# A change to a kernel

A Trainium2 kernel in raw Bass. Each change is traced through the code before it is run; then its result is given, and at the end why.

## The inputs

From the reference program:

~~~python
D_MODEL = 2048
BATCH = 1
SEQ = 256
DEPTH = 1
GRID_W = 64
CTX_LEN = 256
EPS = 1e-6
MLA_HEADS = 8
MLA_NOPE = 128
MLA_ROPE = 64
MLA_V = 128
MLA_Q_RANK = 512
MLA_KV_RANK = 512
MLA_SCALE = (MLA_NOPE + MLA_ROPE) ** -0.5
ROPE_BASE = 10000.0
NA_HEADS = 4
NA_HEAD_DIM = 128
NA_KH = 8
NA_KW = 16
NA_SCALE = NA_HEAD_DIM ** -0.5
FN_GROUPS = 4
FN_CH = 128
MLA_WIDTH = MLA_HEADS * MLA_V
NA_WIDTH = NA_HEADS * NA_HEAD_DIM
FN_WIDTH = FN_GROUPS * FN_CH
MIX_WIDTH = MLA_WIDTH + NA_WIDTH + FN_WIDTH
IN_SPLITS = (MLA_Q_RANK, MLA_KV_RANK, MLA_ROPE, NA_WIDTH, NA_WIDTH, NA_WIDTH, FN_WIDTH)
IN_COLS = sum(IN_SPLITS)
D_FF = 5632
CONV_W = 3
Q_BLOCK = 128
HEAD_DIM = 64
A_Q_HEADS = 16
A_KV_HEADS = 4
A_GROUP = A_Q_HEADS // A_KV_HEADS
WINDOW = 128
B_HEADS = 16
BLOCK = 128
D_FF_2 = ((8 * D_MODEL // 3 + 255) // 256) * 256
A_Q_W = A_Q_HEADS * HEAD_DIM
A_KV_W = A_KV_HEADS * HEAD_DIM
B_W = B_HEADS * HEAD_DIM
IN_WIDTH = sum(IN_SPLITS_2)
_drawn_inputs = setup_inputs
def setup_inputs(seed=0):
    out = dict(first_inputs(seed))
    for name, value in second_inputs(seed + 1).items():
        if name != "x":
            out[name + "_2"] = value
    return out
def setup_inputs(seed=0):
    import zlib
    import numpy as np
    out = dict(_drawn_inputs(seed))
    spreads = {}
    factors = {'g_attn': 7.577,
     'g_ffn': 3.292,
     'g_q': 8.0,
     'g_kv': 8.0,
     'na_rpb': 8.0,
     'conv_b': 4.058,
     'norm_mix_g_2': 5.144,
     'sink_logits_2': 17.777,
     'norm_ffn_g_2': 4.065,
     'norm_final_g_2': 7.653}
    for name, (base, spread) in spreads.items():
        noise = np.random.default_rng([zlib.crc32(name.encode()), seed]).standard_normal(out[name].shape)
        drawn = base * np.exp(spread * noise) if base else spread * noise
        out[name] = __import__('jax').numpy.asarray(drawn.astype(out[name].dtype))
    for name, factor in factors.items():
        out[name] = (out[name] * factor).astype(out[name].dtype)
    return out
~~~

## The kernel

This version passes the check below. Parts that the changes do not touch are left out, as marked.

~~~python
from contextlib import ExitStack
import numpy as np
import concourse.bass as bass
from concourse import mybir
F32 = mybir.dt.float32
F32R = mybir.dt.float32r
ALU = mybir.AluOpType
ACT = mybir.ActivationFunctionType
AX_X = mybir.AxisListType.X
P = 128
D = 2048
T = 256
KT = D // P
FF = 5632
FT = FF // P
# ... lines 16 to 19 left out
DEEP = 4
CH = 1024
GW = 512
# ... lines 23 to 30 left out
MLA_H, NOPE, ROPE, VD, RANK = 8, 128, 64, 128, 512
RT = RANK // P
MLA_SCALE = (NOPE + ROPE) ** -0.5
NA_H, NA_ROWS, GRID_W, NA_KH, NA_KW = 4, 4, 64, 8, 16
NA_SCALE = 128 ** -0.5
FN_G = 4
HEADS = MLA_H + NA_H
# ... lines 38 to 44 left out
for _name, _n in (("b_first", 4 * KT), ("b_late", 4 * KT), ("g_attn", KT), ("g_ffn", KT),
                  ("g_q", RT), ("g_kv", RT), ("conv_w", 3 * 2 * FT), ("conv_b", 2 * FT),
# ... lines 47 to 55 left out
for _s, _n in (("kn", CPG), ("vn", CPG), ("uqn", 4), ("uqr", 2), ("ukn", 4), ("ukv", 4), ("f", CPG), ("qn", CPG),
               ("out", 4 * CPG), ("up", 22 * CPG), ("down", 2 * FT),
               ("qa", 2 * CPG), ("kva", CPG), ("qkb", 4 * CPG), ("vb", 2 * CPG), ("gates", 4 * KT),
               ("bra", 16), ("brb", 16), ("out2", 4 * CPG), ("up2", 22 * CPG), ("down2", 2 * FT)):
# ... lines 60 to 65 left out
for _s, _per in (("kn", 2), ("vn", 2), ("ukn", 2), ("ukv", 2), ("qn", 2), ("f", 2)):
    for _i in range(2 if _s == "kn" else 0, sum(q[0] == _s for q in CHUNKS)):
        EXTRA[AT[(_s, _i)]] = _per + (_s == "vn" and 1 <= _i <= 4)
# ... lines 69 to 86 left out
    for _ in range(EXTRA.get(_c, 0)):
# ... lines 88 to 90 left out
PLACE = [_p % (RR + DEEP) if _p < N_DEEP else (_p - N_DEEP) % RR for _p in range(len(SEQ))]
# ... lines 92 to 105 left out
OM_HI_STEP = {12: 0, 14: 2, 15: 1, 18: 3}
OM_LO_STEP = {12: 0, 14: 2, 18: 3}
OM_ORDER = {0: 1, 2: 2, 1: 3, 3: 4}
SUMS = {}
N_SUMS = 0
for _s, _n in (("out", 12), ("up", 88), ("down", 16), ("qa", 8), ("kva", 2), ("qkb", 16),
               ("gates", 2 * KT), ("bra", 16), ("out2", 16), ("up2", 88), ("down2", 16)):
# ... lines 113 to 118 stand in the diff
ROWS = {}
N_ROWS = 0
for _s, _n in (("kva", 2), ("vb", 4)):
    ROWS[_s] = N_ROWS
    N_ROWS += _n
NORM = {}
_t = 0
# ... lines 126 to 128 left out
def host_tables():
# ... lines 130 to 135 left out
    for half, where in enumerate((pos // GRID_W, pos % GRID_W)):
        for i in range(n):
            a, b = half * 2 * n + i, half * 2 * n + n + i
# ... lines 139 to 169 left out
def two_blocks(nc, stream, cvec_d, c_bc_d, vecs_d, xc_d, x_d, rpb, w_fnet, base_tab, rope_tab, dft_tab, na_mask,
               stick_tab, dist_tab, g_bc_d, out_d):
    ctx = ExitStack()
    with ctx:
        def sem(name):
            return ctx.enter_context(nc.semaphore(name))
        top = [-(-nc.sbuf_base // 32) * 32]
        def place(name, shape, dt=F32, at=None):
            size = 4 * int(np.prod(shape[1:]))
            if at is None:
                at = top[0]
                top[0] += -(-size // 32) * 32
            assert at + size <= nc.sbuf_usable_end, (name, at + size - nc.sbuf_usable_end)
            return nc.alloc_sbuf_tensor_at(name, shape, dt, offset=at), at
        K1 = 1024
        raw, _ = place("raw", [P, RR, CH])
        first_mod, _ = place("first_mod", [P, KT, 4])
        first_gain, _ = place("first_gain", [P, KT, 2])
        hi, _ = place("hi", [P, R, CH], F32R)
        lo, _ = place("lo", [P, R, CH], F32R)
        x, home = place("x", [P, KT, T])
        tmp, tmp_at = place("tmp", [P, 4, T])
        base, _ = place("base", [P, 2 * P + 3])
        ident, ones, pick, eps0 = base[:, 0:P], base[:, P:2 * P], base[:, 2 * P:2 * P + 2], base[:, 2 * P + 2:2 * P + 3]
        vecs, _ = place("vecs", [P, NV])
        cvec, _ = place("cvec", [P, 2, KT])
        csil, csil_at = place("csil", [P, KT, QUAD])
        mrows, _ = place("mrows", [P, 2, 2 * P])
        late_part, _ = place("late_part", [P, 4 * KT, 2])
        late, _ = place("late", [P, 4 * KT])
        ffn_gain, _ = place("ffn_gain", [P, KT])
        mix_gain, _ = place("mix_gain", [P, KT])
        mask, _ = place("mask", [P, GRID_W])
        std, std_at = place("std", [P, T])
        rinv, _ = place("rinv", [P, 2, T])
        small, _ = place("small", [P, 8 * 24])
        rope, rope_at = place("rope", [P, 2 * T + P])
        cos, sin, rot = rope[:, 0:T], rope[:, T:2 * T], rope[:, 2 * T:2 * T + P]
        top[0] += (32 - top[0]) % 128
# ... lines 209 to 248 stand in the diff
        va, _ = place("va", [P, 2, A_KV * HD], at=reg + 10 * K1)
        qkb, _ = place("qkb", [P, 2 * PAIRS, T], at=reg + 12 * K1)
        vb, _ = place("vb", [P, 2, B_H * HD], at=reg + 28 * K1)
        gates, _ = place("gates", [P, 2 * KT, T], at=reg + 36 * K1)
        W3 = 3 * P
        sa, _ = place("sa", [P, 2, 2, W3], at=reg + 68 * K1)
        saT, _ = place("saT", [P, 2, 2, W3], at=reg + 74 * K1)
        sp_, _ = place("sp_", [P, 2, 2, W3], at=reg + 80 * K1)
        sp_lo, _ = place("sp_lo", [P, 2, 2, W3], F32R, reg + 80 * K1)
        sp_hi, _ = place("sp_hi", [P, 2, W3], F32R, csil_at)
        tri_ones, _ = place("tri_ones", [P, 2 * P], F32R, csil_at + 3 * K1)
        zb, _ = place("zb", [P, 3, 2, W3], at=reg + 86 * K1)
        lnb, _ = place("lnb", [P, 2, W3], at=tmp_at)
# ... lines 262 to 271 stand in the diff
        def vec(name, i=0, n=1):
            o = VEC[name][0] + i
            return vecs[:, o:o + n]
        def half(bank, i):
            return ps[:, bank, i * T:(i + 1) * T]
        def by_two(v):
            return v.rearrange("p (s t) -> p s t", s=2)
        def o2_of(kt):
            return oq[:, kt] if kt < 4 else pair[:, kt]
        def o2_pair(t, part):
            return oq[:, 2 * t:2 * t + 2, part, :] if t < 2 else pair[:, 2 * t:2 * t + 2, part, :]
# ... lines 283 to 289 stand in the diff
        s_dft, s_bias, s_tables2 = sem("dft_landed"), sem("bias_landed"), sem("tables2_landed")
        x_again, stored = sem("x_again"), sem("stored")
        hi_ready, lo_ready, weights_used, extra_used = sem("hi_ready"), sem("lo_ready"), sem("weights_used"), sem("extra_used")
        silu_c, c_ready, mod_used = sem("silu_c"), sem("c_ready"), sem("mod_used")
        sqx_pool = sem("sqx_pool")
        sqx_piece, sqx_added, sqx_sum, stdx, rinvx = sem("sqx_piece"), sem("sqx_added"), sem("sqx_sum"), sem("stdx"), sem("rinvx")
        mod_rows, mod_turned, mod_ready, gain_ready = sem("mod_rows"), sem("mod_turned"), sem("mod_ready"), sem("gain_ready")
# ... lines 297 to 303 left out
        rope_hi, qr_moved = sem("rope_hi"), sem("qr_moved")
        kn_copied, vn_copied = sem("kn_copied"), sem("vn_copied")
        uq_copied, uk_copied, v_copied = sem("uq_copied"), sem("uk_copied"), sem("v_copied")
# ... lines 307 to 340 left out
        def sqx_slot(kt):
# ... lines 342 to 344 left out
            return sqx_cbc[:, i - 6] if i < 10 else (sq_acc[:, 1], sq_slot[:, 0], sq_slot[:, 1])[i - 10]
        def raw_of(p):
            return raw[:, PLACE[p], :] if PLACE[p] < RR else raw_deep[:, PLACE[p] - RR, :]
        def split_view(part, c, k, n):
            return part[:, c % R, 0:k * n].rearrange("p (k n) -> p k n", k=k)
        def split_hi(e, a, b):
            for c in range(a, min(b, N_CHUNKS)):
# ... lines 352 to 355 left out
                if CHUNKS[c][0] == "kr":
                    src = raw_of(p)[:, 0:CH // 2].rearrange("p (k n) -> p k n", n=ROPE)
                    dst = hi[:, c % R, :].rearrange("p (k j n) -> p k j n", j=2, n=ROPE)
                    e.activation(dst[:, :, 0], src, ACT.Copy)
                    e.activation(dst[:, :, 1], src, ACT.Copy).then_inc(hi_ready, 1)
                else:
                    e.activation(hi[:, c % R, :], raw_of(p), ACT.Copy).then_inc(hi_ready, 1)
        def split_lo(e, a, b):
            for c in range(a, min(b, N_CHUNKS)):
                p = POS[("weights", c)]
                e.wait_ge(hi_ready, c + 1)
                if CHUNKS[c][0] == "kr":
                    src = raw_of(p)[:, 0:CH // 2].rearrange("p (k n) -> p k n", n=ROPE)
# ... lines 369 to 377 left out
        def late_dot(e, i):
# ... lines 379 to 382 left out
            e.tensor_tensor_reduce(out=raw_of(p), in0=raw_of(p), in1=c_bc[:, (i % 2) * CH:(i % 2 + 1) * CH], scale=1.0,
# ... lines 384 to 424 left out
        def by_column(e, c, banks, act, kt0):
            e.wait_ge(lo_ready, c + 2)
            for m in range(4):
                for k in range(4):
                    ch = c + k // 2
                    r = features(e, banks[m], split_view(hi, ch, 2, GW)[:, k % 2, tok(m)],
                                 split_view(lo, ch, 2, GW)[:, k % 2, tok(m)], act(kt0 + k), False, k == 3)
# ... lines 432 to 434 left out
        def columns(tile, tt, q, n=1):
            return tile[:, tt, q * GW:(q + n) * GW]
# ... lines 437 to 439 left out
        def _(e):
            e.dma_start(cvec[:], cvec_d).then_inc(s_c_base, 16)
            e.dma_start(base[:], base_tab).then_inc(s_c_base, 16)
            def load(p):
# ... lines 444 to 451 left out
                if SEQ[p][0] == "weights" and CHUNKS[SEQ[p][1]][0] == "kr":
                    e.dma_start(raw_of(p)[:, 0:CH // 2], stream[p, :, 0:CH // 2]).then_inc(landed[PLACE[p]], 16)
                else:
                    e.dma_start(raw_of(p), stream[p]).then_inc(landed[PLACE[p]], 16)
            for i in range(4):
                e.dma_start(xc[:, 4 * i:4 * i + 4], xc_d[:, 4 * i:4 * i + 4]).then_inc(s_xc[i], 16)
# ... lines 458 to 463 left out
            e.dma_start(c_bc[:], c_bc_d).then_inc(s_cbc_rope, 16)
# ... lines 465 to 467 left out
            def store(tt, q, n):
                e.dma_start(out_d[tt * P:(tt + 1) * P, q * GW:(q + n) * GW], columns(out_sb, tt, q, n)).then_inc(stored, 16)
# ... lines 470 to 480 left out
        def square(e, n, src, scale=None):
            if n >= 2:
                e.wait_ge(sq_added, n - 1)
            if scale is None:
                e.activation(sq_slot[:, n % 2], src, ACT.Square).then_inc(sq_piece, 1)
            else:
                e.activation(sq_slot[:, n % 2, 0], src[:, 0], ACT.Square, scale=scale[:, 0:1])
                e.activation(sq_slot[:, n % 2, 1], src[:, 1], ACT.Square, scale=scale[:, 1:2]).then_inc(sq_piece, 1)
        def add_square(e, n, acc, first, apart=1):
            e.wait_ge(sq_piece, n + 1)
            if first:
                e.tensor_copy(acc, sq_slot[:, n % 2]).then_inc(sq_added, 1)
            else:
                e.wait_ge(sq_added, n + 1 - apart)
                e.tensor_tensor(acc, acc, sq_slot[:, n % 2], ALU.add).then_inc(sq_added, 1)
# ... lines 496 to 500 left out
        def root(e, name):
# ... lines 502 to 505 left out
            e.activation(std[:], ps[:, STAT[name], 0:T], ACT.Sqrt, bias=vec("eps"), scale=1.0 / (n * P))\
                .then_inc(std_ready, 1)
        def inv_rms(e, name, slot=0):
            idx = NORM[name][2]
            e.wait_ge(std_ready, idx + 1)
            e.reciprocal(rinv[:, slot, :], std[:]).then_inc(rinv_ready, 1)
            e.wait_ge(rinv_ready, idx + 1)
        def norm_scale(e, name, t, src, g, slot=0, out=None):
            if out is None:
                out = tmp[:, t % 4, :]
            e.scalar_tensor_tensor(out=out, in0=src, scalar=g, in1=rinv[:, slot, :], op0=ALU.mult, op1=ALU.mult)\
# ... lines 517 to 528 left out
        def norm_hi_part(e, name, shift=None):
            for t in range(KT):
# ... lines 531 to 534 left out
                e.activation(pair[:, t, 0, :], tmp[:, t % 4, :], ACT.Copy if shift is None else ACT.Identity, bias=b)\
# ... lines 536 to 559 left out
        def gained_hi(e, name, t):
            e.activation(pair[:, t, 0, :], x[:, t, :], ACT.Copy, scale=GAIN[name](t)).then_inc(norm_hi, 1)
# ... lines 562 to 571 left out
        def _(e):
            e.memset(csil[:], 0.0).then_inc(zeroed, 1)
            for j, kt in enumerate(POOL_SQ):
                e.wait_ge(s_xc[kt // 4], 16)
                e.tensor_tensor(tmp[:, 2 * (j > 0):2 * (j > 0) + 2, :], xc[:, kt], xc[:, kt], ALU.mult).then_inc(sqx_pool, 1)
# ... lines 577 to 581 left out
            for kt in range(KT):
                if kt >= 2:
                    e.wait_ge(xc_lo, kt - 1)
                e.tensor_tensor(tmp[:, 2 * (kt % 2):2 * (kt % 2) + 2, :], xc[:, kt], rinv[:], ALU.mult)\
                    .then_inc(xc_scaled, 1)
            e.wait_ge(c_sq, 2)
            e.tensor_tensor(sq_acc[:, 0], sq_slot[:, 0], sq_slot[:, 1], ALU.add).then_inc(c_added, 1)
            for m in range(1, RT):
                e.wait_ge(c_sq, 2 + m + 1)
                e.wait_ge(c_added, m)
                e.tensor_tensor(sq_acc[:, 1], sq_acc[:, 1], sq_slot[:, (m - 1) % 2], ALU.add).then_inc(c_added, 1)
        @block.scalar
        def _(e):
# ... lines 595 to 598 left out
            def rows(kt):
# ... lines 600 to 602 left out
                e.activation(mrows[:, kt % 2, :], ps[:, 6, 0:2 * P], ACT.Copy).then_inc(mod_rows, 1)
            def first_hi(kt):
# ... lines 605 to 607 left out
                for v in range(2):
                    e.activation(t[:, v, :], t[:, v, :], ACT.Identity, bias=first_mod[:, kt, 2 + v:3 + v],
                                 scale=first_gain[:, kt, v:v + 1]).then_inc(xc_mod, 1)
                e.wait_ge(xc_mod, 2 * kt + 2)
                e.activation(both[:, kt, 0], t, ACT.Copy).then_inc(xc_hi, 1)
            for kt in ACT_SQ:
                e.wait_ge(s_xc[kt // 4], 16)
                e.activation(sqx_slot(kt), xc[:, kt], ACT.Square).then_inc(sqx_piece, 1)
            e.wait_ge(sqx_sum, 1)
            e.activation(rinv[:].rearrange("p s t -> p (s t)"), ps[:, 5, :], ACT.Sqrt, bias=eps0, scale=1.0 / D)\
# ... lines 618 to 625 left out
            to = BASE["kn"] + 2
# ... lines 627 to 629 left out
            for b in range(2):
                e.activation(sq_slot[:, b], by_two(ps[:, b, :]), ACT.Square).then_inc(c_sq, 1)
                for i in range(2):
                    e.activation(cqn[:, 2 * b + i, 0, :], half(b, i), ACT.Copy, scale=vec("g_q", 2 * b + i))\
                        .then_inc(cq_hi, 1)
            for m in range(RT):
# ... lines 636 to 639 left out
                dst = sq_acc[:, 1] if m == 0 else sq_slot[:, (m - 1) % 2]
                e.activation(dst, by_two(ps[:, 2 + m, :]), ACT.Square).then_inc(c_sq, 1)
                e.activation(ckvn[:, m, 0, :], ps[:, 2 + m, :], ACT.Copy, scale=vec("g_kv", m)).then_inc(ckv_hi, 1)
# ... lines 643 to 648 left out
            e.activation(tmp[:, 0, :], half(6, 0), ACT.Copy).then_inc(kr_copied, 1)
            e.activation(tmp[:, 3, :], half(6, 1), ACT.Copy).then_inc(kr_copied, 1)
            e.wait_ge(s_cbc_rope, 32)
            e.activation(c_bc[:], c_bc[:], ACT.Silu).then_inc(c_ready, 1)
            e.preload_act_table_set("sqrt_and_others")
            at = upto(at, "kn", CPG - 1)
            e.wait_ge(weights_used, BASE["kn"] + CPG)
            for m in range(4):
                e.activation(kn[:, m], by_two(ps[:, (7, 0, 1, 2)[m], :]), ACT.Copy).then_inc(kn_copied, 1)
            at = upto(at, "vn", 5)
            e.wait_ge(c_stat, 1)
            e.activation(std[:], half(7, 0), ACT.Sqrt, bias=vec("eps"), scale=1.0 / RANK).then_inc(c_std, 1)
            e.wait_ge(c_stat, 2)
            e.activation(rinv[:].rearrange("p s t -> p (s t)"), ps[:, 0, :], ACT.Sqrt, bias=vec("eps"),
                         scale=1.0 / RANK).then_inc(c_std, 1)
            e.wait_ge(c_stat, 3)
            e.activation(small[:, 160:164], ps[:, 1, 0:4], ACT.Sqrt, bias=vec("eps"), scale=1.0 / RANK)\
                .then_inc(c_std, 1)
            e.wait_ge(kr_roped, 1)
            e.activation(khigh[:], tmp[:, 2:4, :], ACT.Copy).then_inc(rope_hi, 1)
            at = upto(at, "vn", CPG - 1)
            e.wait_ge(weights_used, BASE["vn"] + CPG)
            for tt in range(4):
                e.activation(vn[:, tt, :], ps[:, 3 + tt, :], ACT.Copy).then_inc(vn_copied, 1)
            for r in range(NA_ROWS):
                a0 = NA_KH - 1 - r
                src = rpb[:, :, a0:a0 + NA_ROWS, :].rearrange("w h a c -> w h (a c)")
                e.dma_start(bias[(r % 2) * GRID_W:(r % 2 + 1) * GRID_W, :, r // 2, :], src).then_inc(s_bias, 16)
# ... lines 677 to 679 left out
            e.activation(qeven[0:ROPE], qrope[0:ROPE], ACT.Copy).then_inc(rope_hi, 1)
            e.activation(qodd[ROPE:P], qrope[ROPE:P], ACT.Copy).then_inc(rope_hi, 1)
            at = upto(at, "ukv", 2)
            e.wait_ge(q_roped, 4)
            e.dma_start(qeven[ROPE:P].bitcast(F32), qrope_lo[0:ROPE].bitcast(F32)).then_inc(qr_moved, 16)
            e.dma_start(qodd[0:ROPE].bitcast(F32), qrope_lo[ROPE:P].bitcast(F32)).then_inc(qr_moved, 16)
            for gg in range(2):
                e.wait_ge(weights_used, BASE["ukv"] + 2 * (gg + 1))
# ... lines 688 to 695 stand in the diff
            e.dma_start(dft_c[:], dft_tab[:, 4 * T:4 * T + 2 * P]).then_inc(s_dft, 16)
            e.wait_ge(q_roped, 2)
            e.dma_start(dft[:], dft_tab[:, 0:4 * T]).then_inc(s_dft, 16)
            e.dma_start(wfn[:], w_fnet.rearrange("g c d -> c g d")).then_inc(s_dft, 16)
            N = 2 * HEADS
            for n in range(N + 2):
                h, t = n // 2, n % 2
                if n == 2 * CPG:
                    e.wait_ge(weights_used, BASE["qn"] + CPG)
                    e.activation(qn[:, 0:2, :], by_two(ps[:, 1, :]), ACT.Copy).then_inc(qn_copied, 1)
                    e.activation(qn[:, 2:4, :], by_two(ps[:, 2, :]), ACT.Copy).then_inc(qn_copied, 1)
                if n < N:
# ... lines 708 to 710 left out
                    src = ps[:, 3 + n % 3, :] if h < MLA_H else prob[:, h % 2, t, :]
                    e.activation(prob[:, h % 2, t, :], src, ACT.Exp, bias=small[:, 24 + n:25 + n],
                                 scale=MLA_SCALE if h < MLA_H else 1.0,
                                 accum_out=small[:, 48 + n:49 + n]).then_inc(exps, 1)
                if n in OM_HI_STEP:
                    c = OM_HI_STEP[n]
                    e.wait_ge(weights_used, BASE["qn"] + 4)
                    e.wait_ge(o_raw, 2 * c + 2)
                    e.activation(pair[:, 2 * c:2 * c + 2, 0, :], qnope[:, 2 * c:2 * c + 2, :], ACT.Copy).then_inc(om_hi, 1)
                if n == 17:
                    e.wait_ge(fn_copied, 2)
                    for c in (0, 2):
                        e.activation(pair[:, HEADS + c:HEADS + c + 2, 0, :], of_raw[:, c:c + 2, :], ACT.Copy).then_inc(of_hi, 1)
                if n < CPG:
                    at = upto(at, "f", n + 1)
                elif n < 2 * CPG:
                    at = upto(at, "qn", n - CPG + 1)
                elif n in OUT_STEP:
                    at = upto(at, "out", OUT_STEP[n] + 1)
                if n in (9, 10, 11, 12):
                    e.wait_ge(uv_done, n - 8)
                    e.activation(uv[:, n - 9, :], ps[:, 7, :], ACT.Copy).then_inc(uv_copied, 1)
                if n in (15, 16):
                    e.wait_ge(fn_done, n - 14)
                    e.activation(of_raw[:, 2 * (n - 15):2 * (n - 15) + 2, :], by_two(ps[:, 7, :]), ACT.Copy)\
# ... lines 736 to 739 left out
                if 1 <= n <= N:
# ... lines 741 to 745 left out
                    e.activation(probT[:, hh % 2, :, (i % 2) * P:(i % 2 + 1) * P],
                                 ps[:, 6, :].rearrange("p (k q) -> p k q", k=4), ACT.Copy).then_inc(flips_copied, 1)
                if n >= 3 and n % 2:
                    hh = (n - 3) // 2
                    e.wait_ge(mixed, hh + 1)
                    if hh < MLA_H:
                        e.activation(qnope[:, hh, :], half(0, hh % 2), ACT.Copy).then_inc(o_raw, 1)
                    else:
                        e.activation(pair[:, hh, 0, :], half(0, hh % 2), ACT.Copy).then_inc(on_hi, 1)
                if n == CPG - 1:
                    e.wait_ge(weights_used, BASE["f"] + CPG)
                    for tt in range(2):
                        e.activation(f_sb[:, tt, :], ps[:, 1 + tt, :], ACT.Copy).then_inc(f_copied, 1)
            def out_squares(g):
                for i in range(2):
# ... lines 761 to 764 left out
                    else:
                        e.wait_ge(sq_added, SQ["ffn"] + 6)
                        for a in range(2):
                            e.wait_ge(resid, RES["out"] + t + a + 1)
                            e.activation(sq_slot[:, 1, a], x[:, t + a, :], ACT.Square).then_inc(last_square, 1)
# ... lines 770 to 829 left out
            def ffn(s_up, s_down, n_ffn, conv, hid, gate, val):
                def turn(j):
                    b = BASE[s_up] + TURN * j
                    u = SUMS[s_up] + 8 * j
                    def centre_tap(group_, buf, m):
                        f = FT * group_ + m + 4 * j
                        e.activation(buf[:, m, :], tmp[:, m, :], ACT.Identity, bias=vec("conv_b", f),
                                     scale=vec("conv_w", 2 * FT + f)).then_inc(centre, 1)
                    def hidden(m):
                        e.wait_ge(prod, 44 * n_ffn + m + 1 + 4 * j)
                        e.activation(hid[:, 4 * j + m, 0, :], val[:, m, :], ACT.Copy).then_inc(hid_hi, 1)
                    for m in range(4):
                        c = b + LEAD + CPG + 2 * m
                        split_hi(e, c, c + 2)
                        if conv:
                            e.wait_ge(sums_ready, u + m + 1)
                            centre_tap(0, gate, m)
                        else:
                            e.wait_ge(gate_scaled, 4 * j + m + 1)
                            e.activation(gate[:, m, :], tmp[:, m, :], ACT.Silu).then_inc(silu_done, 1)
                    for m in range(4):
                        c = b + LEAD + 2 * CPG + 2 * m
                        split_hi(e, c, c + 2)
                        if conv:
                            e.wait_ge(sides, 2 * m + 2 + 16 * j)
                            e.activation(gate[:, m, :], gate[:, m, :], ACT.Silu).then_inc(silu_done, 1)
                            e.wait_ge(sums_ready, u + 4 + m + 1)
                            centre_tap(1, val, m)
# ... lines 858 to 863 left out
            ffn("up", "down", 0, True, hid, gate, val)
            e.wait_ge(late_gain, 2)
            onto_x_gained(BASE["down"] + LEAD + CPG, "down", FT // 2, down_tiles)
# ... lines 867 to 869 left out
            e.activation(std[:], rinv[:, 1, :], ACT.Sqrt, bias=vec("eps")).then_inc(std_ready, 1)
# ... lines 871 to 877 left out
            for tt in range(2):
                e.activation(va[:, tt, :], ps[:, 2 + tt, 0:A_KV * HD], ACT.Copy, scale=small[:, 170 + tt:171 + tt])\
# ... lines 880 to 882 left out
            for g in range(2):
# ... lines 884 to 886 left out
                for tt in range(2):
                    e.activation(vb[:, tt, g * GW:(g + 1) * GW], ps[:, 4 + 2 * g + tt, :], ACT.Copy,
                                 scale=small[:, 170 + tt:171 + tt]).then_inc(rows_copied, 1)
            e.wait_ge(s_tables2, 32)
            e.activation(tri_ones[:, 0:P], stick[:, W3:W3 + P], ACT.Copy).then_inc(rows_copied, 1)
            e.activation(tri_ones[:, P:2 * P], ones, ACT.Copy).then_inc(rows_copied, 1)
            e.preload_act_table_set("natural_log_exp_and_others")
            def o2_split(t):
                e.wait_ge(o2_raw, 2 * (t % 4) + 2)
                e.activation(o2_pair(t, 0), qkb[:, 2 * t:2 * t + 2, :], ACT.Copy).then_inc(o2_hi, 1)
            for i in range(PAIRS + 2):
# ... lines 898 to 900 left out
                if i < PAIRS:
                    e.wait_ge(sw_neg, 2 * (i + 1))
                    e.activation(small[:, 128:132], small[:, 132:136], ACT.Exp).then_inc(sw_exps, 1)
                    for h in range(2):
                        for b_ in range(2):
                            q = slice(0, P) if b_ == 0 else slice(P, W3)
                            k = 2 * h + b_
                            e.activation(sa[:, i % 2, h, q], sa[:, i % 2, h, q], ACT.Exp,
                                         bias=small[:, 136 + k:137 + k],
                                         accum_out=small[:, 140 + k:141 + k]).then_inc(sw_exps, 1)
                hi_of(1)
                if i < PAIRS:
# ... lines 913 to 917 left out
                    e.activation(lnb[:], lnb[:], ACT.Exp, scale=-1.0).then_inc(sb_step, 1)
                    e.wait_ge(sb_step, 3 * i + 2)
                    e.activation(lnb[:], lnb[:], ACT.Ln, bias=1.0).then_inc(sb_ln, 1)
                if 1 <= i <= PAIRS:
# ... lines 922 to 925 left out
                    e.activation(saT[:, n % 2], ps[:, 4:6, 0:W3], ACT.Copy).then_inc(sw_flipc, 1)
                hi_of(2)
                hi_of(3)
                if i < PAIRS:
# ... lines 930 to 932 left out
                    e.activation(sp_hi[:], sp_[:, i % 2], ACT.Copy).then_inc(sb_step, 1)
# ... lines 934 to 937 left out
                if i >= 2:
                    n = i - 2
                    e.wait_ge(mixed2, 4 * (n + 1))
                    e.activation(qkb[:, n::PAIRS, :], ps[:, 7, :].rearrange("p (b t) -> p b t", b=2), ACT.Copy)\
# ... lines 942 to 958 left out
            for g in range(4):
# ... lines 960 to 962 left out
                for m in range(2):
                    t = 4 * g + 2 * m
                    e.wait_ge(merged, t + 2)
                    e.activation(pair2[:, t:t + 2, 0, :], gates[:, t:t + 2, :], ACT.Copy).then_inc(m_hi, 2)
# ... lines 967 to 970 left out
            def copy_turned(n):
                q, tt, bank = turned_at(n)
                e.wait_ge(tok_turned, n + 1)
                e.activation(columns(x_tok, tt, q), bank, ACT.Copy).then_inc(tok_act, 1)
            def square_tokens(q, tt):
# ... lines 976 to 978 left out
                e.activation(tmp[:, 2 * tt:2 * tt + 2, :].rearrange("p a t -> p (a t)"), columns(x_tok, tt, q), ACT.Square,
                             accum_out=small[:, 8 + 2 * q + tt:9 + 2 * q + tt]).then_inc(tok_act, 1)
# ... lines 981 to 985 left out
            e.wait_ge(hid_lo, 2 * FT)
            e.dma_start(g_bc[:], g_bc_d).then_inc(s_tables2, 16)
# ... lines 988 to 1000 left out
            for tt in range(2):
                square_tokens(3, tt)
                e.wait_ge(tok_act, 15 + 2 * tt)
                e.activation(small[:, 26 + tt:27 + tt], small[:, 14 + tt:15 + tt], ACT.Sqrt, bias=small[:, 24 + tt:25 + tt],
                             scale=1.0 / D).then_inc(tok_act, 1)
# ... lines 1006 to 1009 left out
        def _(e):
# ... lines 1011 to 1028 left out
            e.reciprocal(rinv[:], rinv[:]).then_inc(rinvx, 1)
# ... lines 1030 to 1038 left out
            for m in range(RT):
                e.wait_ge(cq_hi, m + 1 if m % 2 else m + 2)
                e.scalar_tensor_tensor(out=cqn[:, m, 1, :], in0=half(m // 2, m % 2), scalar=vec("g_q", m),
                                       in1=cqn[:, m, 0, :].bitcast(F32), op0=ALU.mult, op1=ALU.subtract).then_inc(cq_lo, 1)
            for m in range(RT):
                e.wait_ge(ckv_hi, m + 1)
                e.scalar_tensor_tensor(out=ckvn[:, m, 1, :], in0=ps[:, 2 + m, :], scalar=vec("g_kv", m),
                                       in1=ckvn[:, m, 0, :].bitcast(F32), op0=ALU.mult, op1=ALU.subtract).then_inc(ckv_lo, 1)
# ... lines 1047 to 1055 left out
            e.tensor_tensor(tmp[:, 2, :], half(2, 0), sin, ALU.mult).then_inc(kr_mul, 1)
# ... lines 1057 to 1061 left out
            e.reciprocal(rinv[:], rinv[:]).then_inc(c_rinv, 1)
            at = upto(at, "vn", 7)
            e.reciprocal(small[:, 160:164], small[:, 160:164]).then_inc(c_rinv, 1)
# ... lines 1065 to 1080 left out
            for g in range(4):
                e.wait_ge(weights_used, BASE["ukn"] + g + 1)
                for m in range(2):
                    h = 2 * g + m
                    bk = (7, 0, 1, 2, 7, 0, 5, 6)[h]
                    e.tensor_tensor(knope(h), by_two(ps[:, bk, :]), rinv[:], ALU.mult).then_inc(uk_copied, 1)
# ... lines 1087 to 1098 left out
            e.tensor_tensor(qrope_lo[0:ROPE], qrope[0:ROPE], qeven[0:ROPE].bitcast(F32), ALU.subtract).then_inc(q_roped, 1)
# ... lines 1100 to 1102 left out
            def om_low(c):
                e.wait_ge(om_hi, OM_ORDER[c])
                e.wait_ge(mixed, MLA_H if c % 2 else MLA_H // 2)
                e.tensor_tensor(pair[:, 2 * c:2 * c + 2, 1, :], qnope[:, 2 * c:2 * c + 2, :],
                                pair[:, 2 * c:2 * c + 2, 0, :].bitcast(F32), ALU.subtract).then_inc(om_lo, 1)
            for n in range(N + 2):
# ... lines 1109 to 1111 left out
                if n < N:
                    e.wait_ge(scores, n + 1)
                    bk = ps[:, 3 + n % 3, :]
                    if h >= MLA_H:
                        if n == 2 * MLA_H:
                            e.wait_ge(bias_masked, NA_H)
# ... lines 1118 to 1122 left out
                        e.tensor_scalar(pb[:, T:2 * T], bk[:, T:2 * T], NA_SCALE, None, ALU.mult).then_inc(biased, 1)
                        e.wait_ge(biased, 2 * (n - 2 * MLA_H + 1))
                        e.tensor_reduce(small[:, n:n + 1], pb, AX_X, ALU.max).then_inc(maxed, 1)
                    else:
                        e.tensor_reduce(small[:, n:n + 1], bk, AX_X, ALU.max).then_inc(maxed, 1)
                    e.wait_ge(maxed, n + 1)
                    e.tensor_scalar(small[:, 24 + n:25 + n], small[:, n:n + 1],
                                    -(MLA_SCALE if h < MLA_H else 1.0), None, ALU.mult).then_inc(negmax, 1)
# ... lines 1131 to 1142 left out
                if n < N:
                    e.wait_ge(exps, n + 1)
                    e.reciprocal(small[:, 72 + n:73 + n], small[:, 48 + n:49 + n]).then_inc(recips, 1)
                    e.wait_ge(recips, n + 1)
                    pb = prob[:, h % 2, t, :]
                    e.tensor_scalar(pb, pb, small[:, 72 + n:73 + n], None, ALU.mult).then_inc(probs, 1)
                if n in (13, 14):
                    e.wait_ge(spec_done, n - 12)
                    e.tensor_copy(spec[:, 2 * (n - 13):2 * (n - 13) + 2, :], by_two(ps[:, 7, :])).then_inc(spec_copied, 1)
# ... lines 1152 to 1158 left out
                if n >= 2 * MLA_H + 3 and n % 2:
                    hh = (n - 3) // 2
                    e.wait_ge(on_hi, hh - MLA_H + 1)
# ... lines 1162 to 1179 left out
            def by_rinv(n, m):
                e.wait_ge(sums_ready, SUMS["down2"] + n + 1)
                e.tensor_tensor(tmp[:, m, :], tmp[:, m, :], rinv[:, 0, :], ALU.mult).then_inc(scaled, 1)
# ... lines 1183 to 1265 left out
            def ffn(s_up, s_down, n_ffn, conv, hid, gate, val):
                def turn(j):
# ... lines 1268 to 1292 left out
                    def gate_by_rinv(m):
                        e.wait_ge(sums_ready, u + m + 1)
                        e.tensor_tensor(tmp[:, m, :], tmp[:, m, :], rinv[:, 0, :], ALU.mult).then_inc(gate_scaled, 1)
# ... lines 1296 to 1342 left out
            e.tensor_tensor(rinv[:, 1, :], rinv[:, 0, :], rinv[:, 0, :], ALU.mult).then_inc(mix_ms, 1)
# ... lines 1344 to 1352 left out
            e.tensor_tensor(rinv[:, 1, :], rinv[:, 1, :], rinv[:, 0, :], ALU.mult).then_inc(mix_ms, 1)
# ... lines 1354 to 1359 left out
            for g in range(2):
                if g:
# ... lines 1362 to 1364 left out
                    e.tensor_copy(small[:, 170:172], ps[:, 3, 0:2]).then_inc(r_copied, 1)
# ... lines 1366 to 1399 left out
            def gate_sums(g):
# ... lines 1401 to 1405 left out
                e.tensor_tensor(v, v, rinv[:, 1, :].unsqueeze(1).to_broadcast([P, 2, T]), ALU.mult).then_inc(gates_raw, 1)
            for i in range(PAIRS + 2):
# ... lines 1408 to 1412 left out
                if i < PAIRS:
# ... lines 1414 to 1431 left out
                    e.tensor_tensor(small[:, 144:148], small[:, 144:148], sk, ALU.max).then_inc(sw_max, 1)
                    e.wait_ge(sw_max, 3 * i + 3)
                    e.tensor_tensor(small[:, 132:136], sk, small[:, 144:148], ALU.subtract).then_inc(sw_neg, 1)
                    e.tensor_scalar(small[:, 136:140], small[:, 144:148], -1.0, None, ALU.mult).then_inc(sw_neg, 1)
# ... lines 1436 to 1443 left out
                if i < PAIRS:
                    e.wait_ge(sw_exps, 5 * (i + 1))
                    e.tensor_tensor(small[:, 148:152], small[:, 140:144], small[:, 128:132], ALU.add).then_inc(sw_sum, 1)
                    e.wait_ge(sw_sum, 2 * i + 1)
                    e.reciprocal(small[:, 152:156], small[:, 148:152]).then_inc(sw_sum, 1)
# ... lines 1449 to 1489 left out
            for g in range(4):
# ... lines 1491 to 1494 left out
                for m in range(2):
                    v = gates[:, KT + 4 * g + 2 * m:KT + 4 * g + 2 * m + 2, :]
                    e.tensor_tensor(v, v, by_two(ps[:, 4 + 2 * (g % 2) + m, :]), ALU.mult).then_inc(gated, 2)
# ... lines 1498 to 1525 left out
            e.tensor_copy(small[:, 0:2], ps[:, 3, 0:2]).then_inc(r_copied, 1)
# ... lines 1527 to 1543 left out
            e.tensor_tensor(small[:, 20:22], small[:, 8:10], small[:, 10:12], ALU.add).then_inc(tok_rinv, 1)
            e.wait_ge(tok_rinv, 1)
            e.tensor_tensor(small[:, 22:24], small[:, 20:22], small[:, 12:14], ALU.add).then_inc(tok_rinv, 1)
            e.wait_ge(tok_rinv, 2)
            e.tensor_scalar(small[:, 24:26], small[:, 22:24], 1.0 / D, vec("eps"), ALU.mult, ALU.add).then_inc(tok_rinv, 1)
            split_lo(e, N_CHUNKS - 8, N_CHUNKS)
            for tt in range(2):
# ... lines 1551 to 1556 left out
                e.reciprocal(small[:, 28 + tt:29 + tt], small[:, 26 + tt:27 + tt]).then_inc(tok_rinv, 1)
# ... lines 1558 to 1560 left out
                e.scalar_tensor_tensor(out=columns(out_sb, tt, 3), in0=columns(x_tok, tt, 3), scalar=r,
                                       in1=g_bc[:, 3 * GW:4 * GW], op0=ALU.mult, op1=ALU.mult).then_inc(out_dve, 1)
                e.tensor_scalar(columns(out_sb, tt, 2), columns(out_sb, tt, 2), r, None, ALU.mult).then_inc(out_dve, 1)
        @block.tensor
        def _(e):
# ... lines 1566 to 1625 left out
            add_squares(sq_acc[:, 0], False, True).then_inc(sqx_sum, 1)
# ... lines 1627 to 1663 left out
            def statistics(kt):
                if kt == 8:
                    e.wait_ge(kn_copied, 4)
                    e.wait_ge(c_added, RT)
# ... lines 1668 to 1676 left out
                    e.matmul(half(2, 0), rot, tmp[:, 0, :], start=True, stop=True).then_inc(kr_turned, 1)
# ... lines 1678 to 1680 left out
            for g in range(4):
                def uqn_jobs(kt, whi, wlo, first_, last, g=g):
                    if kt == 0:
                        if g == 0:
                            e.wait_ge(c_std, 3)
                            e.wait_ge(cq_lo, RT)
# ... lines 1687 to 1701 left out
            for g in range(4):
                def ukn_jobs(kt, whi, wlo, first_, last, g=g):
                    for m in range(2):
# ... lines 1705 to 1713 left out
                        bk = (7, 0, 1, 2, 7, 0, 5, 6)[2 * g + m]
# ... lines 1715 to 1718 left out
                if g == 0:
                    e.wait_ge(uq_copied, 6)
                    for t in range(4):
                        e.matmul(half(3 + t // 2, t % 2), rot, qrope[:, t, :], start=True, stop=True).then_inc(q_turned, 1)
            for gg in range(2):
                def ukv_jobs(kt, whi, wlo, first_, last, gg=gg):
                    for tt in range(4):
# ... lines 1726 to 1734 left out
                        bk = ((1, 2, 3, 4), (5, 6, 7, 0))[gg][tt]
# ... lines 1736 to 1738 left out
            def score(n):
                h, q, out = n // 2, tok(n % 2), ps[:, 3 + n % 3, :]
                if n < 3:
                    e.wait_ge(v_copied, (3, 4, 5)[n])
                elif n - 3 < 2 * MLA_H:
                    e.wait_ge(exps, n - 2)
                else:
                    e.wait_ge(biased, 2 * (n - 3 - 2 * MLA_H + 1))
                if h < MLA_H:
                    if n == 0:
                        e.wait_ge(q_roped, 4)
                        e.wait_ge(uk_copied, MLA_H)
# ... lines 1751 to 2230 left out
def lay_out(inputs):
# ... lines 2232 to 2255 left out
    out = dict(
        stream=lay_stream(g), cvec=np.stack([cols(g["c"]), cols(g["c_ctx"])], axis=1),
        c_bc=np.broadcast_to(g["c"].reshape(1, D), (P, D)), vecs=vecs,
        g_bc=np.broadcast_to(g["norm_final_g_2"].reshape(1, D), (P, D)),
        xc=np.stack([tiles(g["x"]), tiles(g["ctx"])], axis=2), x=tiles(g["x"]), rpb=toeplitz(g["na_rpb"][0]),
# ... lines 2261 to 2277 left out
~~~

## The check

Each version is built for the chip and then run in the instruction-level simulator with its race detector on. The run must end, and the outputs must be finite and agree with the reference within bounds. A version can fail by a data race, a semaphore race, a deadlock, NaN or inf, wrong values, a read of memory that it has not written, or a refusal by the build. The simulator fills memory that was never written with NaN and refuses most reads of bytes that still belong to an earlier tile.

## Change 1, to the kernel above

~~~diff
--- before.py
+++ after.py
@@ -113,6 +113,7 @@
     SUMS[_s] = N_SUMS
     N_SUMS += _n
 BY_TOKEN = 3
+V_APART = (3, 11)
 GATE_SLOTS = [(2, 1, 1, 1, 1)] * 5 + [(2, 2, 1, 1, 1)] * 4 + [(2, 0, 0, 0, 4)]
 GATE_AT = [[sum(map(sum, GATE_SLOTS[:i])) + sum(GATE_SLOTS[i][:k]) for k in range(6)] for i in range(PAIRS + 2)]
 assert GATE_AT[-1][-1] == 4 * KT
@@ -209,40 +210,42 @@
         pair, both_at = place("pair", [P, KT, 2, T], F32R)
         reg = top[0]
         assert reg + 96 * K1 + 96 <= nc.sbuf_usable_end, reg + 96 * K1 - nc.sbuf_usable_end
-        both, _ = place("both", [P, KT, 2, 2, T], F32R, both_at)
-        holes, _ = place("holes", [P, 2 * KT, 2, T], F32, both_at)
-        xc, _ = place("xc", [P, KT, 2, T], at=reg + 32 * K1)
-        kn, _ = place("kn", [P, NA_H, 2, T], at=reg + 32 * K1)
-        vn, _ = place("vn", [P, 4, GW], at=reg + 40 * K1)
-        cqn, _ = place("cqn", [P, RT, 2, T], F32R, reg + 48 * K1)
-        qn, _ = place("qn", [P, NA_H, T], at=reg + 48 * K1)
-        f_sb, _ = place("f_sb", [P, 2, GW], at=reg + 52 * K1)
-        bias, _ = place("bias", [P, NA_H, 2, T], at=reg + 56 * K1)
-        raw_deep, _ = place("raw_deep", [P, DEEP, CH], at=reg + 64 * K1)
-        ckvn, _ = place("ckvn", [P, RT, 2, 2 * T], F32R, reg + 64 * K1)
-        prob, _ = place("prob", [P, 2, 2, 2 * T], at=reg + 64 * K1)
-        probT, _ = place("probT", [P, 2, 4, T], at=reg + 72 * K1)
-        c_bc, _ = place("c_bc", [P, D], at=reg + 80 * K1)
+        SHIFT = 96
+        reg1 = reg + SHIFT
+        both, _ = place("both", [P, KT, 2, 2, T], F32R, both_at + SHIFT)
+        holes, _ = place("holes", [P, 2 * KT, 2, T], F32, both_at + SHIFT)
+        xc, _ = place("xc", [P, KT, 2, T], at=reg1 + 32 * K1)
+        kn, _ = place("kn", [P, NA_H, 2, T], at=reg1 + 32 * K1)
+        vn, _ = place("vn", [P, 4, GW], at=reg1 + 40 * K1)
+        cqn, _ = place("cqn", [P, RT, 2, T], F32R, reg1 + 48 * K1)
+        qn, _ = place("qn", [P, NA_H, T], at=reg1 + 48 * K1)
+        f_sb, _ = place("f_sb", [P, 2, GW], at=reg1 + 52 * K1)
+        bias, _ = place("bias", [P, NA_H, 2, T], at=reg1 + 56 * K1)
+        raw_deep, _ = place("raw_deep", [P, DEEP, CH], at=reg1 + 64 * K1)
+        ckvn, _ = place("ckvn", [P, RT, 2, 2 * T], F32R, reg1 + 64 * K1)
+        prob, _ = place("prob", [P, 2, 2, 2 * T], at=reg1 + 64 * K1)
+        probT, _ = place("probT", [P, 2, 4, T], at=reg1 + 72 * K1)
+        c_bc, _ = place("c_bc", [P, D], at=reg1 + 80 * K1)
         qnope, _ = place("qnope", [P, MLA_H, T], at=home)
         qrope, _ = place("qrope", [P, MLA_H // 2, T], at=home + 8 * K1)
         qrope_lo, _ = place("qrope_lo", [P, MLA_H // 2, T], F32R, home + 8 * K1)
-        qeven, _ = place("qeven", [P, MLA_H // 2, T], F32R, reg + 48 * K1)
+        qeven, _ = place("qeven", [P, MLA_H // 2, T], F32R, reg1 + 48 * K1)
         qodd, _ = place("qodd", [P, MLA_H // 2, T], F32R, csil_at)
         klow, _ = place("klow", [P, 2, T], F32R, home + 12 * K1)
         khigh, _ = place("khigh", [P, 2, T], F32R, home + 14 * K1)
         dft, _ = place("dft", [P, 4 * T], at=tmp_at)
         dft_c, _ = place("dft_c", [P, 2 * P], at=std_at)
         wfn, _ = place("wfn", [P, FN_G, P], at=rope_at)
-        uv, _ = place("uv", [P, FN_G, 2 * T], at=reg + 88 * K1)
-        spec, _ = place("spec", [P, FN_G, T], at=reg + 52 * K1)
-        of_raw, _ = place("of_raw", [P, FN_G, T], at=reg + 88 * K1)
+        uv, _ = place("uv", [P, FN_G, 2 * T], at=reg1 + 88 * K1)
+        spec, _ = place("spec", [P, FN_G, T], at=reg1 + 52 * K1)
+        of_raw, _ = place("of_raw", [P, FN_G, T], at=reg1 + 88 * K1)
         hid, _ = place("hid", [P, FT, 2, T], F32R, reg)
-        sq_acc, _ = place("sq_acc", [P, 2, 2, T], at=reg + 88 * K1)
-        sq_slot, _ = place("sq_slot", [P, 2, 2, T], at=reg + 92 * K1)
+        sq_acc, _ = place("sq_acc", [P, 2, 2, T], at=reg1 + 88 * K1)
+        sq_slot, _ = place("sq_slot", [P, 2, 2, T], at=reg1 + 92 * K1)
         sqx_home, _ = place("sqx_home", [P, 6, 2, T], at=home)
-        sqx_cbc, _ = place("sqx_cbc", [P, 4, 2, T], at=reg + 80 * K1)
-        gate, _ = place("gate", [P, 4, T], at=reg + 88 * K1)
-        val, _ = place("val", [P, 4, T], at=reg + 92 * K1)
+        sqx_cbc, _ = place("sqx_cbc", [P, 4, 2, T], at=reg1 + 80 * K1)
+        gate, _ = place("gate", [P, 4, T], at=reg1 + 88 * K1)
+        val, _ = place("val", [P, 4, T], at=reg1 + 92 * K1)
         qa, _ = place("qa", [P, PAIRS, T], at=reg)
         oq, _ = place("oq", [P, 4, 2, T], F32R, reg)
         ka, _ = place("ka", [P, 2, T], at=reg + 8 * K1)
@@ -262,10 +265,10 @@
         dist, _ = place("dist", [P, 2 * P], at=reg + 95 * K1)
         stick, _ = place("stick", [P, 4 * P], at=rope_at)
         x_tok, _ = place("x_tok", [P, 2, D], at=both_at)
-        hid2, _ = place("hid2", [P, FT, 2, T], F32R, reg + 96)
-        gate2, _ = place("gate2", [P, 4, T], at=reg + 88 * K1 + 96)
-        val2, _ = place("val2", [P, 4, T], at=reg + 92 * K1 + 96)
-        g_bc, _ = place("g_bc", [P, D], at=reg + 88 * K1 + 96)
+        hid2, _ = place("hid2", [P, FT, 2, T], F32R, reg + SHIFT)
+        gate2, _ = place("gate2", [P, 4, T], at=reg + 88 * K1 + SHIFT)
+        val2, _ = place("val2", [P, 4, T], at=reg + 92 * K1 + SHIFT)
+        g_bc, _ = place("g_bc", [P, D], at=reg + 88 * K1 + SHIFT)
         out_sb, _ = place("out_sb", [P, 2, D], at=both_at + 16 * K1)
         pair2, _ = place("pair2", [P, KT, 2, T], F32R, reg)
         ps = ctx.enter_context(nc.psum_tensor("ps", [P, 8, 512], F32))
@@ -283,7 +286,9 @@
         def knope(h):
             return holes[:, KT + 2 * h:KT + 2 * h + 2, 1, :]
         def v_of(k, h):
-            return holes[:, 4 * k + h // 2, 1, (h % 2) * VD:(h % 2 + 1) * VD]
+            return v_tile(4 * k + h // 2)[:, (h % 2) * VD:(h % 2 + 1) * VD]
+        def v_tile(j):
+            return mrows[:, j // 8, :] if j in V_APART else holes[:, j, 1, :]
         landed = [sem(f"landed{i}") for i in range(RR + DEEP)]
         s_c_base, s_vecs, s_cbc_rope = sem("c_base_landed"), sem("vecs_landed"), sem("cbc_rope_landed")
         s_xc = [sem(f"xc_landed{i}") for i in range(4)]
@@ -688,8 +693,12 @@
                 e.wait_ge(c_rinv, 3)
                 for tt in range(4):
                     bk = ((1, 2, 3, 4), (5, 6, 7, 0))[gg][tt]
-                    e.activation(holes[:, 4 * tt + 2 * gg:4 * tt + 2 * gg + 2, 1, :], by_two(ps[:, bk, :]), ACT.Copy,
-                                 scale=small[:, 160 + tt:161 + tt]).then_inc(v_copied, 1)
+                    j, r = 4 * tt + 2 * gg, small[:, 160 + tt:161 + tt]
+                    if j + 1 in V_APART:
+                        e.activation(v_tile(j), half(bk, 0), ACT.Copy, scale=r)
+                        e.activation(v_tile(j + 1), half(bk, 1), ACT.Copy, scale=r).then_inc(v_copied, 1)
+                    else:
+                        e.activation(holes[:, j:j + 2, 1, :], by_two(ps[:, bk, :]), ACT.Copy, scale=r).then_inc(v_copied, 1)
                 if gg == 0:
                     at = upto(at, "ukv", 4)
             e.wait_ge(uq_copied, 6)
~~~

### Trace

1. The hunks, in order.
- Adds the constant `V_APART = (3, 11)`.
- Adds `SHIFT = 96` and `reg1 = reg + SHIFT`. `both` and `holes` move to `both_at + 96`. `xc`, `kn`, `vn`, `cqn`, `qn`, `f_sb`, `bias`, `raw_deep`, `ckvn`, `prob`, `probT`, `c_bc`, `qeven`, `uv`, `spec`, `of_raw`, `sq_acc`, `sq_slot`, `sqx_cbc`, `gate` and `val` move to `reg1`. `pair` (at `both_at`) and `hid`, `qa`, `oq`, `ka`, `va` onward (at `reg`) stay.
- `hid2`, `gate2`, `val2`, `g_bc`: the literal 96 becomes `SHIFT`, same addresses.
- `v_of` goes through `v_tile(j)`: tiles 3 and 11 live in `mrows[:, 0]` and `mrows[:, 1]`.
- The ScalarE copy of V splits into two activations when `j + 1` is 3 or 11; one `v_copied` increment per `tt`.

2. Space and alignment. The highest moved tile, `val` or `sq_slot`, ends at reg1 + 96K = reg + 98304 + 96, which is exactly what `assert reg + 96 * K1 + 96 <= nc.sbuf_usable_end` allows. 96 is a multiple of 4, so fp32 alignment holds. `pair` is 16·2·256·4 = 32768 bytes, so reg = both_at + 32K. `both` ends at both_at + 64K + 96 = reg1 + 32K, the start of `xc`. No new overlap among the moved tiles.

3. The V loop by hand.
- gg=0: j = 0, 4, 8, 12, all in the else branch.
- gg=1: tt=0 gives j=2, bank 5, split. tt=1 gives j=6, bank 6, whole. tt=2 gives j=10, bank 7, split. tt=3 gives j=14, bank 0, whole.
- `half(bk, i)` is [128, 256], as are `holes[:, j, 1, :]` and `mrows[:, j // 8, :]` (2·P = 256). 3//8 = 0 and 11//8 = 1, both in range.
- `v_copied` still ends at 8, so the waits `(3, 4, 5)[n]` keep their meaning.
- `v_of(k, h)` reaches tile 3 at k=0, h=6,7 and tile 11 at k=2, h=6,7; both go to `mrows`, matching the writes.

4. The first split activation carries no increment. It reads bank 5 (tt=0) and writes `holes[:, 2, 1]`. In `score`, n=2 writes bank 3 + 2 = 5 after `v_copied >= 5`, which comes from the second activation. The Trainium skill (PSUM — Partial Sum Buffer) gives ScalarE a strict FIFO queue and says an increment attached to an engine instruction fires at its completion. The second activation is an engine instruction behind the first, as in `square` with a scale. The two write different tiles and neither reads the other. Closed.

5. Is `mrows` free? `rows(kt)` writes it on ScalarE early, in the same queue. Its readers are left out. The V copy waits `weights_used >= BASE["ukv"] + 4`, reached only after matmuls that needed `first_mod`, which is downstream of the `mod_rows`/`mod_turned` steps. No printed line shows a later use of `mrows`; the late modulation uses `late_part`.

6. What the shift does to `pair` against `holes`. Offsets from both_at: `pair[:, t, part]` covers t·2048 + part·1024, 1024 bytes long. Before, `holes[:, j, 1]` coincided with `pair[:, j, 1]`, and the hi half `pair[:, j, 0]` missed V. Now `holes[:, j, 1]` covers j·2048 + 1120 to (j+1)·2048 + 96. So V tile j spills 96 bytes into `pair[:, j+1, 0]`. Those bytes are elements 232 to 255 of the tile, the odd head's last columns. Every hi write to `pair[:, t, 0]` now overwrites the tail of V tile t−1. Tile j = 4k + h//2 serves heads 2(j%4) and 2(j%4)+1.

7. The `om_hi` writes: `pair[:, 2c:2c+2, 0]` hits V tiles 2c−1 and 2c, after `o_raw >= 2c + 2`. `o_raw` follows `mixed >= hh + 1`, so heads 0 to 2c+1 have finished their V matmuls.
- n=12, c=0: pair 0 and 1; tile 0, heads 0,1; `o_raw >= 2` covers them. Pair 0 hi hits `both[:, 0, 0]` bytes, as before.
- n=14, c=2: pair 4 and 5; tile 3 (heads 6,7) and tile 4 (heads 0,1). `o_raw >= 6` covers only heads 0 to 5. Tile 3 would be clobbered while live, and it now sits in `mrows`. Tile 4 is covered.
- n=15, c=1: pair 2 and 3; tile 1 (heads 2,3) and tile 2 (heads 4,5). `o_raw >= 4` covers heads to 3 only. Does anything cover head 5? ScalarE has already passed `o_raw >= 6` at n=14. Is that wait satisfiable at n=14? The copy for hh=(n−3)//2 gives hh=5 at n=13, so `o_raw` reaches 6. Tile 2 is dead, ordered by `wait_ge(mixed, 6)` at n=13.
- n=18, c=3: pair 6 and 7; tiles 5 and 6, heads 2 to 5; `o_raw >= 8` with hh=7 at n=17. Covered.

8. The n=17 write of `pair[:, 12:16, 0]` (HEADS = 12) hits tiles 11, 12, 13, 14. This line stands before the `mixed >= 8` wait of that trip, so only heads 0 to 6 are known done (hh=6 at n=15). Tile 11 holds head 7 in its tail and is moved to `mrows[:, 1]`. Tiles 12, 13, 14 serve heads 0 to 5 and are dead. Tile 15 is not hit by a hi write; its tail lands at reg, inside `holes` itself.

9. The `on_hi` writes, hh = 8 to 11, hit tiles 7 to 10 after `mixed >= hh + 1 >= 9`. All MLA heads are done, including tile 7 for heads 6,7.

10. The lo writes. `pair[:, t, 1]` covers t·2048 + 1024 to 2048, overlapping V tile t only, as before, plus 96 bytes of the dead hi part of `both`. `om_low` waits `mixed >= 8` for odd c (tiles 2,3,6,7) and `>= 4` for even c (tiles 0,1,4,5, heads 0 to 3). Still sufficient. `knope` starts at holes index 16, at reg + 96 and above, clear of `pair`.

11. Moved tiles against unmoved ones at `reg`.
- `hid` spans reg to reg + 88K (44·2048 = 90112); `gate` now starts 96 bytes above it, no overlap.
- `hid` overlaps the tail of tile 15 and, in its top region, attention tiles shifted by 96; it is written after the "out" projection, which needs all heads.
- `uv`, `of_raw`, `sq_acc`, `sq_slot` overlap one another exactly as before.
- Second block: `dist` at reg + 95K ends at reg + 96K, inside `val` and `sq_slot` in both versions. `zb` (reg + 86K to 95K) overlaps the same tiles as before. `sq_slot` now coincides with `val2`, and `sq_acc` with `gate2`, while `g_bc` spans both; they overlapped almost wholly before.
- `raw_deep` at reg1 + 64K keeps its relation to `ckvn` and `xc`. The waits of these phases are partly left out.

12. Weighing. The shift creates real overlaps of V tails with `pair` hi writes. Of tiles serving heads 6,7, tiles 3 and 11 are hit while live and are moved; tile 7 is hit late and tile 15 never. The riskiest remaining access is the n=15 write over tile 2, closed by `e.wait_ge(mixed, hh + 1)` at n=13 and `o_raw >= 6` at n=14 on the same engine. The residual risk is an unseen use of `mrows`. The forecast is a pass.

Verdict before the run: it passes the check (chance of passing: 82 in 100).

### Result

The version failed with a data race.

~~~text
RaceCondition: Single-core race (core 0)
WRITE(mrows_60) without proper synchronization with prior op WRITE(qodd_89) that updates qr_moved to 32, but this WRITE only waited on qr_moved >= 0. The prior op is SDMA packets on HWDGE queue of Activation (qActDynamicHW) engines 0,1,2,3,4,5,6,7,8,9,10,11,12,13,14,15 (#6 on engine 0).
Prior Instruction I-2612 : ACT DMACopy out=[dt.float32@qodd_89_set:[[1024, 64], [1, 1024]]] in=[dt.float32@qrope_lo_87_set+65536:[[1024, 64], [1, 1024]]] queue=qActDynamicHW mode=Copy oob_is_err=True cce_op=AluOpType.bypass single_packet=False ant_dge_precooked=False  update:S[qr_moved]+=16
Current Instruction I-2628 : ACT Activation out=[dt.float32@mrows_60_set:[[512, 128], [1, 256]]] in=[dt.float32@ps_set+2816:[[4096, 128], [1, 256]], 0, dt.float32@small_68_set+160:[[192, 128], [1, 1]], 0] func=ActivationFunctionType.Copy  update:S[v_copied]++1
~~~

## Trying a fix

The message sets the activation's write to `mrows_60` in I-2628 against the DMA write of `qodd_89` in I-2612, which brings `qr_moved` to 32; the activation waits for no count of it. `qodd` takes 4·256·4 = 4096 bytes from `csil_at`, and `mrows` (2048 bytes) is placed straight after `csil`. `QUAD` is left out, likely 32, which makes `mrows` the place of `qodd[:, 2:4]`. The PSUM offset 2816 = 5·512 + 256 is bank 5's second half: V tile 3. `v_tile` in the change set this off. Waiting for 32 would still overwrite query data that the scores need, so both V tiles need another home. `rinv` is 2048 bytes, has no printed alias and is last read here by the `knope` products; `uk_copied` at 8 ends those.

~~~diff
--- before.py
+++ after.py
@@ -289,5 +289,5 @@
             return v_tile(4 * k + h // 2)[:, (h % 2) * VD:(h % 2 + 1) * VD]
         def v_tile(j):
-            return mrows[:, j // 8, :] if j in V_APART else holes[:, j, 1, :]
+            return rinv[:, j // 8, :] if j in V_APART else holes[:, j, 1, :]
         landed = [sem(f"landed{i}") for i in range(RR + DEEP)]
         s_c_base, s_vecs, s_cbc_rope = sem("c_base_landed"), sem("vecs_landed"), sem("cbc_rope_landed")
@@ -696,4 +696,5 @@
                     j, r = 4 * tt + 2 * gg, small[:, 160 + tt:161 + tt]
                     if j + 1 in V_APART:
+                        e.wait_ge(uk_copied, MLA_H)
                         e.activation(v_tile(j), half(bk, 0), ACT.Copy, scale=r)
                         e.activation(v_tile(j + 1), half(bk, 1), ACT.Copy, scale=r).then_inc(v_copied, 1)
~~~

Tiles 3 and 11 leave the bytes of `qodd`, and the wait orders their copies after all eight reads of `rinv` on VectorE. It cannot block: nothing printed makes those eight copies depend on V. The next printed use of `rinv` is a norm after the output projection, when head 7 is done. No space is added. The risks are a left-out use of `rinv` during attention and a second fault of the shift; both look small. Chance of passing: 82 in 100.

The patched version passed the check.

The pass confirms that tiles 3 and 11 work in `rinv`, clear of `qodd`; the patched version was not run on a chip. The patch cures the fault and keeps the shift and the split copies. The added wait was not tested alone and is likely redundant: ScalarE has already passed `e.wait_ge(q_roped, 4)`, and a printed `q_roped` increment follows the `knope` loop on VectorE. That `rinv` is otherwise idle is a guess at left-out lines, which the pass supports.

## Why change 1 failed

Two tiles that share bytes can be used in turn only if the first is dead when the second is written. `qodd` has just been filled and its readers are left out, so it is very likely live here, and order alone would then not help. The Trainium skill (DMA: Bandwidth & Descriptors) adds that a DMA's data has landed only once its full semaphore increment arrives; the issuing engine's program order does not show that it has landed.

Before the change the overlap existed, but the only printed write to `mrows`, in `rows(kt)`, serves the early modulation; its calls are left out, and they likely came ahead of the writes to `qodd`.

A chip would likely be harmed: V and rotary queries share bytes, and the scores likely still read `qodd`, so a wait alone would not cure it (not run).

The trace in hindsight. Step 5 asked "Is `mrows` free?" and closed with "No printed line shows a later use of `mrows`". It searched by name and assumed that no other tile shares those bytes. The diff's context prints `place("qodd", [P, MLA_H // 2, T], F32R, csil_at)`. `csil` is 64·`QUAD` bytes, so the 4096 bytes of `qodd` run into `mrows` for any `QUAD` under 64. `sp_hi` (3072 bytes) and `tri_ones` at `csil_at + 3 * K1` also show 4 KiB used from there. The DMA into `qodd` stands just above the V loop, with no `qr_moved` wait printed between them.

Step 12 called the risk "an unseen use of `mrows`"; the use was printed, under the name `qodd`. In step 10 the extra 96 bytes belong to the lo part of `both` for odd t. The patched version passed with the shift in place, so no second fault showed.

To carry over. When a change parks new data in a buffer that looks dead, in a kernel that places tiles by address, form the buffer's byte range and check every tile placed with `at=` that can reach it, including one anchored at the preceding allocation and larger than it. A later compute write is not ordered behind a DMA merely because the same engine issued the DMA earlier; a wait for the full count of the DMA's semaphore, or on something that itself waited for it, orders the two.
